# A change to a kernel

A Trainium2 kernel in Tile. Each change is traced through the code before it is run; then its result is given, and at the end why.

## The inputs

From the reference program:

~~~python
D_MODEL = 1024
BATCH = 1
SEQ = 1024
DEPTH = 4
DEC_BATCH = 8
DEC_SEQ = 4
PAST_LEN = 4096
PAGE_SIZE = 128
N_MIXERS = 3
N_LAYERS_A = (DEPTH + 2) // 3
N_LAYERS_B = (DEPTH + 1) // 3
N_LAYERS_C = DEPTH // 3
D_CONV = D_MODEL
CONV_A_WIDTH = 3
N_HEADS = 16
HEAD_DIM = D_MODEL // N_HEADS
N_KV = 2
HPG = N_HEADS // N_KV
D_ATT = N_HEADS * HEAD_DIM
CMP_BLOCK = 32
SLC_BLOCK = 64
CMP_PER_SLC = SLC_BLOCK // CMP_BLOCK
TOP_N = 16
N_LOCAL = 2
WINDOW = 512
Q_BLOCK = 32
NEG_INF = -1e30
FORCE = 1e9
D_RNN = D_MODEL
N_RG_BLOCKS = 4
RG_BLOCK = D_RNN // N_RG_BLOCKS
CONV_C_WIDTH = 4
RG_C = 8.0
ALPHA = (2 * DEPTH) ** 0.25
BETA = (8 * DEPTH) ** -0.25
LN_EPS = 1e-5
kernel_name = 'hybrid_conv_nsa_rglru_deepnorm_step'
~~~

The reference program's inputs, by name, type and shape:

~~~text
x_prompt: float32 [1, 1024, 1024]
x_sample: float32 [8, 4, 1024]
cache_nsa_kv: float32 [1, 320, 128, 4, 2, 64]
cache_nsa_win: float32 [1, 8, 512, 2, 2, 64]
state_conv_a: float32 [2, 8, 2, 1024]
state_lru_h: float32 [1, 8, 1024]
state_lru_conv: float32 [1, 8, 3, 1024]
page_table: int32 [8, 32]
ln_g: float32 [4, 1024]
ln_b: float32 [4, 1024]
a_w_in: float32 [2, 1024, 4096]
a_conv_w: float32 [2, 3, 1024]
a_w_out: float32 [2, 1024, 1024]
b_w_in: float32 [1, 1024, 2864]
b_w_cmp: float32 [1, 2, 32, 2, 64]
b_w_out: float32 [1, 1024, 1024]
c_w_in: float32 [1, 1024, 2048]
c_conv_w: float32 [1, 4, 1024]
c_conv_b: float32 [1, 1024]
c_w_a: float32 [1, 4, 256, 256]
c_b_a: float32 [1, 1024]
c_w_x: float32 [1, 4, 256, 256]
c_b_x: float32 [1, 1024]
c_lam: float32 [1, 1024]
c_w_out: float32 [1, 1024, 1024]
~~~

## The kernel

This version passes the check below. Parts that the changes do not touch are left out, as marked.

~~~python
import heapq
from contextlib import ExitStack, contextmanager
import numpy as np
import concourse.bass as bass
import concourse.tile as tile
from concourse import mybir
F32 = mybir.dt.float32
F32R = mybir.dt.float32r
I32 = mybir.dt.int32
AF = mybir.ActivationFunctionType
ALU = mybir.AluOpType
AX = mybir.AxisListType
PSUM = bass.MemoryType.PSUM
DRAM = bass.MemoryType.DRAM
P = 128
D = 1024
NCH = 8
TP = 1024
TS = 32
T = TP + TS
TC = 352
# ... lines 22 to 26 left out
LNW = 2112
DMA_SCRATCH = 2048
def shape_constants():
# ... lines 30 to 54 left out
    for pr in range(4):
        kb, kt = np.arange(TS) // 4, np.arange(TS) % 4
# ... lines 57 to 95 left out
    def bitcast(self, dt):
        return self.make(lambda r: r.bitcast(dt), self.idx, dtype=dt)
# ... lines 98 to 102 left out
    def rearrange(self, pat, **sizes):
        return self.make(lambda r: r.rearrange(pat, **sizes), regroup(self.idx, pat, sizes))
# ... lines 105 to 155 left out
    def tile(self, shape, dtype, name=None, tag=None, keep=False):
        if not self.rec.on:
            return self.pool.tile(list(shape), dtype, name=name or self.tag, tag=self.tag, bufs=self.bufs)
        if self not in self.rec.rings:
            self.rec.rings.append(self)
        t = Tile(self, tuple(shape), dtype, name or self.tag)
        t.keep = keep
        return View(t, None, None, np.arange(int(np.prod(shape[1:]))).reshape(shape[1:]), 0, shape[0], dtype)
# ... lines 164 to 173 left out
    def tile(self, shape, dtype, name, tag=None, bufs=1):
        tag = tag or name
        if tag not in self.rings:
            self.rings[tag] = Ring(self.rec, self.pool, tag, bufs)
        if bufs > 1 or not self.rec.on:
            return self.rings[tag].tile(shape, dtype, name)
        if tag not in self.views:
            self.views[tag] = self.rings[tag].tile(shape, dtype, name, keep=True)
        return self.views[tag]
# ... lines 183 to 189 left out
class Rec:
# ... lines 191 to 206 left out
        self.keys = {}
# ... lines 208 to 235 left out
    def add(self, eng, real, name, a, k):
        a, k = list(a), dict(k)
        rk, wk = k.pop("rk", ()), k.pop("wk", ())
        out = k.get("out", a[0] if a else None)
        outs = [x for x in (out, k.get("accum_out")) if isinstance(x, View)]
        ins = [x for x in a + list(k.values()) if isinstance(x, View) and not any(x is o for o in outs)]
        def fn():
            f = lambda x: x.real() if isinstance(x, View) else x
            getattr(real, name)(*[f(x) for x in a], **{q: f(x) for q, x in k.items()})
        return self.record(eng, name, self.cost(eng, name, a, k, out), fn, outs, ins, out, rk, wk, a, k)
# ... lines 246 to 305 left out
    def lay(self):
# ... lines 307 to 400 left out
        if len(order) != len(ops):
            done = {id(o) for o in order}
# ... lines 403 to 421 left out
class Trunk:
# ... lines 423 to 438 left out
        self.dp = self.pool("scratch", 1, space=DRAM)
# ... lines 440 to 458 left out
    def big(self, dt=F32, w=LNW):
        return self.bp.tile([P, LNW], dt, name="big")[:, 0:w]
# ... lines 461 to 465 left out
    def ct(self, w=512, dt=F32):
        return self.cc.tile([P, 512], dt, name="c")[:, 0:w]
# ... lines 468 to 491 left out
    def split(self, hi, lo, src, eng_hi="act", eng_lo="dve"):
        nc = self.nc
        if eng_hi == "act":
            nc.scalar.copy(hi, src)
        else:
            nc.vector.tensor_copy(hi, src)
        e = nc.vector if eng_lo == "dve" else nc.gpsimd
        e.tensor_sub(lo, src, hi.bitcast(F32))
# ... lines 500 to 535 left out
    def mm(self, pm):
        return pm.tile([P, 512], F32, name="mm", tag="mm")
    def aux(self, pm, dt=F32):
        return pm.tile([P, 512], dt, name="aux", tag="aux")
    def load_x(self, pm, first=()):
        nc, io = self.nc, self.io
        X = [self.view2(self.xt()) for _ in range(NCH)]
# ... lines 543 to 554 left out
        for grp in (toks[0:3], toks[3:6], toks[6:9]):
# ... lines 556 to 564 left out
    def out_phase(self, pm, wsrc, U, X, ln, lp, res=None, done={}, spill=None, final=None, nxt=()):
# ... lines 566 to 571 left out
        W = {}
# ... lines 573 to 681 left out
    def final_phase(self, pm, wsrc, U, X, ln, lp):
# ... lines 683 to 690 left out
        W, R, gb = {}, {}, []
# ... lines 692 to 708 left out
        def norm(j):
# ... lines 710 to 732 left out
            for h in range(2):
                for i in range(3):
                    r0 = 32 if i == 2 else 0
# ... lines 736 to 799 left out
    def layer_a(self, pm, a, X, lp, side=None, nxt=()):
# ... lines 801 to 803 left out
        U = [None] * NCH
# ... lines 805 to 817 left out
        for c in range(NCH):
# ... lines 819 to 822 left out
            W, hs, th = {}, {}, {}
# ... lines 824 to 916 left out
    def layer_c(self, pm, X, lp):
# ... lines 918 to 922 left out
        U = [None] * NCH
        def conv_in(c, js):
            if c not in UC:
                W = self.get_w(("c", c), lambda: self.load_w(win[:, c * P:(c + 1) * P], ("c", c)))
# ... lines 927 to 1014 left out
        def gate_out(c):
            h2, i = H[c // 2], c % 2
            W = self.load_w(win[:, D + c * P:D + (c + 1) * P], ("z", c))
# ... lines 1018 to 1044 left out
    def make_final(self, pm):
# ... lines 1046 to 1049 left out
        def final(c, j, d):
            for i, (o, n) in enumerate(((0, P), (P, P), (2 * P, 96))):
# ... lines 1052 to 1055 left out
                if c % 4 == 3:
                    r = self.ct(512)
# ... lines 1058 to 1062 left out
                    cs = slice((c // 4) * 512, (c // 4 + 1) * 512)
                    m = min(n, TP - t0)
# ... lines 1065 to 1068 left out
    def cache_setup(self, pm):
        nc, io = self.nc, self.io
        self.raw = self.dp.tile([NB, P, 8, 2, 4, P], F32, name="raw")
        self.kcd = self.dp.tile([P, NB, 256], F32, name="kcd")
        pt = self.cp.tile([NB, 32], I32, name="pt")
        nc.sync.dma_start(pt, io["page_table"])
        st = self.ct(512)
        self.cst("e4", st[:, 0:P])
        nc.vector.tensor_copy(st[0:NB, P:P + 32], pt)
        ps = self.aux(pm)
        nc.tensor.transpose(ps[0:32, 0:NB], st[0:NB, P:P + 32], self.idf[0:NB, 0:NB])
        nc.vector.tensor_copy(st[0:32, 256:256 + NB], ps[0:32, 0:NB])
        ps = self.aux(pm)
# ... lines 1082 to 1091 left out
    def compress(self, lp):
# ... lines 1093 to 1095 left out
        acc = self.big()[:, 0:2048].rearrange("p (b f) -> p b f", b=NB)
        for jg in range(8):
# ... lines 1098 to 1101 left out
            for b in range(NB):
                G = self.big()[:, 0:2048]
# ... lines 1104 to 1120 left out
    def rows_w(self, k2, c0, nw, pool):
        nc = self.nc
        w = (self.wp.tile([P, LNW], F32R, name="w", tag="w") if pool is self.wp else self.big(F32R))
        w = w[:, 0:4 * nw].rearrange("p (a k f) -> p a k f", a=2, k=2)
        st = self.wsl(2 * nw).rearrange("p (k f) -> p k f", k=2)
        nc.sync.dma_start(st, self.io["b_w_in"][0][k2 * 256:(k2 + 1) * 256, c0:c0 + nw].rearrange("(k p) f -> p k f", p=P))
        self.split(w[:, 0], w[:, 1], st, "act", "pool" if (c0, k2) in KLO else "dve")
        return w
    def kv_weights(self, half, k2):
        return self.rows_w(k2, D + 384 * half, 384 + 48 * half, self.wp if k2 < 3 else self.bp)
    def first_b(self):
        return [(("kv", 0, k2), lambda k2=k2: self.kv_weights(0, k2)) for k2 in range(4)]
    def q_stack(self, q, ps, c, sl, n):
        nc = self.nc
        g = c // 4
        rh, rl = slice(64 * g, 64 * g + 64), slice(64 - 64 * g, 128 - 64 * g)
        for hl in range(2):
            sc = -0.125 / float(SLOPES[2 * c + hl])
            src = ps[64 * hl:64 * hl + 64, 0:n]
            nc.scalar.activation(q[rh, hl, sl], src, AF.Copy, scale=sc)
            nc.vector.scalar_tensor_tensor(out=q[rl, hl, sl], in0=src, scalar=sc, in1=q[rh, hl, sl].bitcast(F32), op0=ALU.mult, op1=ALU.subtract)
    def q_tile(self):
        return self.bp.tile([P, LNW], F32R, keep=True)[:, 0:2048].rearrange("p (a n) -> p a n", a=2)
    def b_queries(self, pm, X, W, zs):
        nc = self.nc
        q0 = self.q_tile()
        qt = self.wsl(D)
        for h in range(2):
            ps = self.mm(pm)[0:TS]
            n = 0
            for k in range(NCH):
                w = W(h, k // 2)
                xh, xl = X[k][:, 0, TP:T], X[k][:, 1, TP:T]
# ... lines 1154 to 1157 left out
            if h == 0:
                for j in range(3):
                    ps = self.mm(pm)[:, 0:TC]
                    sl = slice(j * TC, (j + 1) * TC)
                    n = 0
                    for k in range(NCH):
                        w = W(0, k // 2)[:, :, k % 2, 0:P]
# ... lines 1165 to 1168 left out
                    self.q_stack(q0, ps, 0, slice(j * TC, min((j + 1) * TC, TP)), TC if j < 2 else 320)
                w = self.load_w(self.io["b_w_in"][0][:, 1840:1840 + P], slot=self.bp)
                for j in range(3):
                    ps = self.mm(pm)[:, 0:TC]
                    self.dense(ps, w, X, j)
                    th = self.ct(TC)
# ... lines 1175 to 1179 left out
        ps = self.aux(pm)[:, 0:256]
        for c in range(NCH):
            nc.tensor.transpose(ps[:, c * TS:(c + 1) * TS], qt[0:TS, c * P:(c + 1) * P], self.idf[0:TS, 0:TS])
        q2 = self.ct(512, F32R).rearrange("p (a c n) -> p a c n", a=2, c=NCH)
        v = ps.rearrange("p (c n) -> p c n", c=NCH)
        self.split(q2[:, 0], q2[:, 1], v, "act", "dve")
        return q2, q0
    def b_project(self, pm, X, bs, ds):
        nc, io = self.nc, self.io
# ... lines 1189 to 1195 stand in the diff
        GS = ds.tile([P, 48], F32, name="GSm")
        zs = bs.tile([P, TS], F32, name="zs")
        self.zd = self.dp.tile([NCH, P, T], F32, name="zd")
        wcm = self.ct(256)
        for q in range(4):
            nc.sync.dma_start(wcm[32 * q:32 * q + 32].rearrange("j (c f) -> j c f", c=2), io["b_w_cmp"][0].rearrange("c j g d -> j c (g d)"))
        eb = ds.tile([P, 60], F32, name="eb")
        self.cst("eb", eb)
        m31 = ds.tile([P, 1], F32, name="m31")
        self.cst("m31", m31)
        rows_p = io["o_nsa_rows_prompt"][0, 0].rearrange("t c g d -> t (c g d)")
        rows_s = io["o_nsa_rows_sample"][0].rearrange("b t c g d -> (b t) (c g d)")
# ... lines 1208 to 1221 stand in the diff
            if half == 0:
                pc = self.aux(pm)[0:32, 0:256]
                side = iter(())
                WQ = {(0, k2): self.rows_w(k2, 0, 512, self.bp) for k2 in range(4)}
            else:
                V = [kept()[:, 0:2048].rearrange("p (g t f) -> p g t f", g=2, t=8) for _ in range(2)]
            for g4 in ((0, 1, 2) if half == 0 else (2, 0, 1)):
# ... lines 1229 to 1232 left out
                for tt in tts:
                    t0 = tt * P if tt < 8 else T - P
                    ps = self.mm(pm)[:, 0:nw]
# ... lines 1236 to 1243 left out
                    kv = self.ct(nw)
# ... lines 1245 to 1253 left out
                    if tt < 8:
                        if half == 0:
                            nc.sync.dma_start(rows_p[t0:t0 + P, 0:384], kv)
                            pr = self.ct(256)
                            nc.gpsimd.tensor_mul(pr, kv[:, 0:256], wcm)
                            nc.tensor.matmul(pc, eb[:, 28 - 4 * tt:60 - 4 * tt], pr, start=tt == 0, stop=tt == 7)
                        else:
# ... lines 1261 to 1263 left out
                            for br, vc in ((0, 0), (1, 256)):
                                src = kv[:, vc:vc + P].rearrange("p (g d) -> p g d", g=2)
                                self.split(V[br][:, :, tt, 0:64], V[br][:, :, tt, 64:128], src, "dve", "pool")
                    else:
# ... lines 1268 to 1270 left out
                        else:
# ... lines 1272 to 1274 left out
                            vt = self.ct(256)
                            for br, vc in ((0, 0), (1, 256)):
                                nc.vector.tensor_copy(vt[0:32, br * P:(br + 1) * P], smp[:, vc:vc + P])
                                self.split(VN[:, br, 0], VN[:, br, 1], vt[0:32, br * P:(br + 1) * P], "dve", "dve")
                    kn.append(kv)
                kc0 = 256 if half == 0 else 128
                br = half
                off = 32 if br == 0 else 0
                ps = self.aux(pm)
                for i, tt in enumerate(tts):
                    nc.tensor.transpose(ps[:, i * P:(i + 1) * P], kn[i][:, kc0:kc0 + P], self.idf)
                if g4 < 2:
                    put_k(br, ps, off + g4 * 512, 512)
                else:
                    self.split(KN[:, br, 0], KN[:, br, 1], ps[:, 96:128], "act", "dve")
            if half == 0:
# ... lines 1291 to 1297 stand in the diff
                def wq(h, k2):
                    if (h, k2) not in WQ:
                        WQ[h, k2] = self.rows_w(k2, 512 * h, 512, self.bp)
                    return WQ[h, k2]
                q2, q0 = self.b_queries(pm, X, wq, zs)
        for _ in side:
            pass
        first = self.Dc["first"] = self.bp.tile([P, LNW], F32, keep=True)
        for t in range(2):
            self.decode_rows(first, t, 0)
        return dict(K=K, KL=KL, V=V, VC=VC, G=G, zs=zs), q0
    def scores(self, ps, QB, ks, pr, n):
        m = 0
        for s in range(2):
            kh, kl = ks[s]
            for a, k in ((0, kh), (0, kl), (1, kh)):
                self.nc.tensor.matmul(ps[:, 0:n], QB[:, a, 2 * pr + s], k, start=m == 0, stop=m == 5)
                m += 1
    def decode_gates(self, pm, GS, bs):
        nc = self.nc
        ghm = bs.tile([P, 16], F32, name="ghm")
        self.cst("ghm", ghm)
        sel = self.ct(512)
        self.cst("sel", sel)
        gm = bs.tile([32, 48], F32, name="gm")
        nc.vector.tensor_copy(gm, GS[96:128])
        GR = bs.tile([P, 4, 3], F32, name="GR")
        ps = self.aux(pm)
        for pr in range(4):
            nc.tensor.matmul(ps[:, pr * 48:(pr + 1) * 48], sel[0:32, pr * P:(pr + 1) * P], gm, start=True, stop=True)
        gt = self.ct(192)
# ... lines 1329 to 1334 left out
    def decode_prepare(self, pm, q2, GR, KN, VN, bs):
        nc, io = self.nc, self.io
        QB = self.bp.tile([P, LNW], F32R, keep=True)[:, 0:2048].rearrange("p (a b m) -> p a b m", a=2, b=NB)
        nc.gpsimd.memset(QB.bitcast(F32), 0.0)
        for a in range(2):
            for h in range(16):
                g, hh, r0 = h // 8, h % 8, 64 * (h % 2)
                src = q2[r0:r0 + 64, a, h // 2].rearrange("p (r s t) -> p r s t", r=4, s=2)
# ... lines 1343 to 1348 left out
        k3 = bs.tile([P, 384], F32, name="k3")
        a = COLS["cb"][0]
        nc.sync.dma_start(k3, io["cst"][:, a:a + 384])
        tab = self.bp.tile([P, LNW], F32, keep=True)
# ... lines 1353 to 1360 left out
        for pr in range(SEL0):
            yield from self.decode_select(pm, pr, self.ct)
    def decode_select(self, pm, pr, ct):
# ... lines 1364 to 1366 left out
        kcn = ct(512).rearrange("p (s f) -> p s f", s=2)
# ... lines 1368 to 1371 left out
        kk = ct(512, F32R).rearrange("p (a n) -> p a n", a=2)
        self.split(kk[:, 0], kk[:, 1], tp[:, 0:256], "act", "dve")
        ps = self.aux(pm)
        self.scores(ps, QB, [(kk[:, 0, s * P:(s + 1) * P], kk[:, 1, s * P:(s + 1) * P]) for s in range(2)], pr, P)
        sc = ct(512)
# ... lines 1377 to 1382 left out
        ps = self.aux(pm)
# ... lines 1384 to 1406 left out
    def decode(self, stack, pm, B, OS):
        nc, io, rec, Dc = self.nc, self.io, self.rec, self.Dc
        QB, PC, SDM, GR, KN, VN = (Dc[k] for k in ("QB", "PC", "SDM", "GR", "KN", "VN"))
        big = lambda n: Ring(rec, self.bp.pool, "big", n, bufs=self.bp.n)
        rS, rK, rX = big(DN[0]), big(DN[1]), big(DN[2])
# ... lines 1412 to 1417 left out
        bS, bO, bK = pm.part("mm", DN[3]), pm.part("mm", 2), pm.part("mm", 3 - DN[3])
        aux = lambda: self.aux(pm)
        kin, vin, A = {}, {}, [dict() for _ in range(4)]
        def fetch(store, t, c):
            if t % 2 == 0 and t // 2 not in store:
                store[t // 2] = rK.tile([P, LNW], F32)
            return self.decode_rows(store[t // 2], t, c)
        def begin(p):
            a = A[p]
# ... lines 1427 to 1429 left out
            a["S"] = [rS.tile([P, LNW], F32)[:, 0:2048].rearrange("p (g f) -> p g f", g=4) for _ in range(2)]
            for br in range(2):
                ps = aux()
                self.scores(ps, QB, [(KN[:, br, 0], KN[:, br, 1])] * 2, p, TS)
                nc.vector.tensor_tensor_reduce(out=SN[:, 32 * br:32 * br + 32], in0=ps[:, 0:TS], in1=Dc["ntm"][:, 32 * p:32 * p + 32], scale=1.0,
                                               scalar=3e38, op0=ALU.add, op1=ALU.min, accum_out=st[:, 8 + br:9 + br])
# ... lines 1436 to 1462 left out
        def weights(p):
            rec.shift = DSH["weights"]
            a = A[p]
# ... lines 1466 to 1477 left out
        def exps(p, i):
            rec.shift = DSH["exps"]
            st = A[p]["st"]
            f = A[p]["S"][i // 2][:, 2 * (i % 2):2 * (i % 2) + 2].rearrange("p g f -> p (g f)")
            nc.scalar.activation(f, f, AF.Exp, bias=st[:, 11:12], scale=-1.0, accum_out=st[:, 12 + i:13 + i])
        def blocks(ws, vs, cols, n=P):
# ... lines 1484 to 1486 left out
            for i, w in enumerate(ws):
# ... lines 1488 to 1493 left out
            for s in range(2):
                for i in range(k):
                    O, c = cur["O"][s], cur["n"]
                    nc.tensor.matmul(O[:, cols:cols + 256], pt[0:n, i, s].rearrange("p a r -> p (a r)"), vs[s][i], start=c[s] == 0, stop=c[s] == 38)
                    c[s] += 1
        cur = {}
        def value_unit(p, u):
            a = A[p]
# ... lines 1502 to 1505 left out
            if u == 0:
                cur["O"], cur["n"] = [bank(bO) for _ in range(2)], [0, 0]
# ... lines 1508 to 1510 left out
                self.split(vc[:, :, 0], vc[:, :, 1], kcn, "act", "pool")
                blocks([PC[:, p]], [[vc[:, s].rearrange("p a f -> p (a f)")] for s in range(2)], 0)
                for br in range(2):
                    v = VN[:, br].rearrange("p a f -> p (a f)")
                    blocks([SN[:, 512 + 32 * br:544 + 32 * br]], [[v], [v]], 0 if br else 256, 32)
            rec.shift = DSH["vals"]
            v = rX.tile([P, LNW], F32R)[:, 0:2048].rearrange("p (s j a f) -> p s j a f", s=2, j=4, a=2)
# ... lines 1518 to 1524 left out
        def finish(p):
            rec.shift = DSH["fin"]
            st = A[p]["st"]
# ... lines 1528 to 1534 left out
            for s in range(2):
                O = cur["O"][s]
                nc.scalar.copy(os_[:, s], O[:, 0:256])
                nc.vector.scalar_tensor_tensor(out=os_[:, s], in0=O[:, 256:512], scalar=st[:, 24 + s:25 + s], in1=os_[:, s], op0=ALU.mult, op1=ALU.add)
# ... lines 1539 to 1553 left out
        for t in range(36 + LAG):
            rec.shift = DSH["sel"]
            for k, g in enumerate(sel):
# ... lines 1557 to 1575 left out
    def prompt_attention(self, ctx, B, q0, OS, ud, bs, wout, res):
        nc = self.nc
        K, KL, V, VC, G = B["K"], B["KL"], B["V"], B["VC"], B["G"]
# ... lines 1579 to 1587 left out
        slot = [self.big(), self.big(), self.wp.tile([P, LNW], F32, name="w", tag="w")]
        posm = slot[0][:, 0:NPOS]
        self.cst("posm", posm)
        X = []
        ring = [t[:, 0:1696] for t in slot[1:]] + [pp.tile([P, 1696], F32, name=f"pr{i}") for i in range(2)]
        rest = [slot[0][:, NPOS + i * TC:NPOS + (i + 1) * TC] for i in range(2)] + [t[:, 1696:1696 + TC] for t in slot[1:]]
        rest.append(pp.tile([P, TC], F32, name="prest"))
        NR, NHL = 4, 4
        ofs, wst, tht = rest[0:2], rest[2:4], rest[4]
        zt = pp.tile([P, 2 * P], F32, name="zt")
        Q = {0: q0}
        O2 = psO.tile([P, 512], F32, name="O")[:, 0:256]
        plan = Plan(OFF)
        add = plan.add
        cnt = {"A": 0, "T": 0, "HL": 0, "wst": 0}
# ... lines 1603 to 1619 stand in the diff
            sl = float(SLOPES[h])
# ... lines 1621 to 1628 stand in the diff
            pos = posm[:, S0 + 1024 - n:S0 + 1024]
            def fa():
                A = x["A"] = psS.tile([P, 2, 512], F32, name="A")
                if not wide:
                    mm(A[:, 0, 0:n + 32], 0, 0, n + 32)
                else:
                    mm(A[:, 0, 0:c0 + w], 0, 32 - c0, 32 + w)
                    mm(A[:, 1, 0:w], 0, 32 + w, 32 + n)
            def fb():
                A = x["B"] = psS.tile([P, 2, 512], F32, name="A")
                if W <= 512:
                    mm(A[:, 0, 0:W], 1, w0, n)
                else:
                    mm(A[:, 0, 0:320], 1, w0, w0 + 320)
                    mm(A[:, 1, 0:320], 1, w0 + 320, n)
                if c0 == 0:
                    mm(A[:, 0, 320:352], 0, 0, 32)
# ... lines 1646 to 1649 left out
            def ta():
                A = x["A"]
                x["st"] = bs.tile([P, 9], F32, name="ast", tag="ast", bufs=NR)
                if not wide:
                    ttr(S[:, 32:32 + n], A[:, 0, 32:32 + n], pos, 1)
                else:
                    f = A.rearrange("p a b -> p (a b)")
                    ssl = f[:, c0:c0 + 2 * (512 - c0)].rearrange("p (a b) -> p a b", a=2)[:, :, 0:w]
                    ttr(S[:, 32:32 + n].rearrange("p (a b) -> p a b", a=2), ssl, pos.rearrange("p (a b) -> p a b", a=2), 1)
                if c0:
                    tcmp(A[:, 0, 0:32])
            def tb():
                A = x["B"]
                if not c0:
                    tcmp(A[:, 0, 320:352])
                if W <= 512:
                    ttr(S[:, 1056:1056 + W], A[:, 0, 0:W], pos, 2)
                else:
                    ttr(S[:, 1056:1696].rearrange("p (a b) -> p a b", a=2), A[:, :, 0:320],
                        slot[0][:, W0:W0 + 2048].rearrange("p (a b) -> p a b", a=2)[:, :, 0:320], 2)
            def fin(k, a, m):
                st = x["st"]
                nc.scalar.activation(S[:, a:a + m], S[:, a:a + m], AF.Exp, bias=st[:, k:k + 1], scale=-1.0, accum_out=st[:, 3 + k:4 + k])
            def norm(k, a, m):
                st = x["st"]
                nc.gpsimd.tensor_scalar(S[:, a:a + m], S[:, a:a + m], G[:, i, 16 * k + h:16 * k + h + 1], st[:, 6 + k:7 + k], op0=ALU.mult, op1=ALU.mult)
# ... lines 1676 to 1684 stand in the diff
            add("r", "DVE", 90, t, lambda: nc.vector.reciprocal(x["st"][:, 6:9], x["st"][:, 3:6]), r=[ps, pc, pw], w=[("st", s)])
            add("n0", "POOL", 354, t, lambda: norm(0, 0, 32), r=[("st", s)], w=[pc])
            add("n1", "POOL", n * .833 + 327, t, lambda: norm(1, 32, n), r=[("st", s)], w=[ps])
            add("n2", "POOL", W * .833 + 327, t, lambda: norm(2, 1056, W), r=[("st", s)], w=[pw])
        def pv(k, c, i):
            g = c // 4
            blocks = [(0, 0)] + [(1, kb) for kb in range(i + 1)] + [(2, kb) for kb in range(max(0, i - 4), i + 1)]
            slots = [(ty, kb, hl) for ty, kb in blocks for hl in range(2)]
            groups = [slots[a:a + 4] for a in range(0, len(slots), 4)]
            Ss = [ring[(2 * k + q) % NR] for q in range(2)]
            O = O2
            total = len(slots)
            done = [0]
            def tr(x, grp):
                tp = x["tp"] = psT.tile([P, 512], F32, name="T")
                for b, (ty, kb, hl) in enumerate(grp):
                    S = Ss[hl]
                    o = (0, 32 + kb * P, 1056 + kb * P - max(0, (i + 1) * P - 640))[ty]
                    nc.tensor.transpose(tp[:, b * P:(b + 1) * P], S[:, o:o + P], self.idf)
            def hi(x, n):
                x["H"] = self.ct(512, F32R)
                nc.scalar.copy(x["H"][:, 0:n], x["tp"][:, 0:n])
            def lo(x, n):
                x["L"] = self.ct(512, F32R)
                nc.vector.tensor_sub(x["L"][:, 0:n], x["tp"][:, 0:n], x["H"][:, 0:n].bitcast(F32))
# ... lines 1710 to 1719 stand in the diff
                x = {}
                n = len(grp) * P
                d = d0 + PVB * y / len(groups)
                keys = set()
                for ty, kb, hl in grp:
                    keys.add(("S", (2 * k + hl) % NR, ty))
                    if ty == 0:
                        keys.add(("S", (2 * k + hl) % NR, 1))
                kt, kh = nxt("T", 2), nxt("HL", NHL)
# ... lines 1729 to 1735 stand in the diff
            ll = o.bitcast(F32R)
            def half():
                for hl in range(2):
                    nc.scalar.copy(of[64 * hl:64 * hl + 64, 0:P], O[64:128, hl * P:(hl + 1) * P])
            def adds():
                for hl in range(2):
                    rs = slice(64 * hl, 64 * hl + 64)
                    nc.vector.tensor_add(o[rs], O[0:64, hl * P:(hl + 1) * P], of[rs, 0:P])
            ko, kp = ("of", k % 2), ("zp", k % 2)
            z = zt[:, k % 2 * P:(k % 2 + 1) * P]
            add("half", "ACT", 320, dn, half, r=[("O", 0)], w=[ko])
            add("adds", "DVE", 404, dn, adds, r=[("O", 0)], w=[ko])
            add("zin", "DMA", 200, dn, lambda: nc.sync.dma_start(z, zd[c][:, i * P:(i + 1) * P]), r=[("zd", c)], w=[kp])
            emit_u(c, i * P, P, o, z, hh, ll, dn, ko, kp, lambda: of[:, 0:256].rearrange("p (a n) -> p a n", a=2))
        U = [None] * NCH
        def emit_u(c, t0, n, o, z, hi, lo, due, ko, kz, src):
            if c == NCH - 1:
                def part(a):
                    if U[c] is None:
                        U[c] = self.big(F32R)
# ... lines 1756 to 1763 left out
            add("uo", "DMA", 200, due, lambda: nc.sync.dma_start(ud[c][:, :, t0:t0 + n].bitcast(F32), src()), r=[ko], w=[("ud", c)])
        jobs = [x for c in range(1, NCH) for x in (("q", c), ("z", c))]
        nf = 12 * len(jobs)
        def weights(k, due, w, src, gate):
            for i in range(4):
# ... lines 1769 to 1771 left out
                def h(i=i, st=st):
                    if i == 0:
                        w["tile"] = self.wp.tile([P, LNW], F32R, name="w", tag="w")
# ... lines 1775 to 1780 left out
                add("Wd", "DMA", 400, d, lambda st=st, part=part: nc.sync.dma_start(st, part), w=[kp], after=gate(d - 3))
                add("Wh", "ACT", 270, d, h, r=[kp], w=[("W", k % 2)])
                add("Wl", "POOL", 690, d, l, r=[kp], w=[("W", k % 2)])
        def job(k, ty, c):
            col = (1840 if ty == "z" else 0) + c * P
            w = {}
            due = lambda s: FOFF + (12 * k + s) * FSPAN / nf
            def gate(d):
                t = int(d - FAHEAD)
                return [ttr_last[t]] if t in ttr_last else []
            weights(k, due, w, win[:, col:col + P], gate)
            if ty == "q":
                Q[c] = None
            for j in range(3):
                x = {}
                sl = slice(j * TC, (j + 1) * TC)
                def quarter(a, x=x, sl=sl):
                    if a == 0:
                        x["ps"] = psD.tile([P, 512], F32, name="D")[:, 0:TC]
                        x["g"] = self.dense_steps(x["ps"], w["t"], X, sl)
# ... lines 1801 to 1807 stand in the diff
                    rh, rl = slice(64 * g, 64 * g + 64), slice(64 - 64 * g, 128 - 64 * g)
                    n = TC if j < 2 else 320
                    cs = slice(j * TC, j * TC + n)
                    for hl in range(2):
                        sc = -0.125 / float(SLOPES[2 * c + hl])
                        def qh(j=j, hl=hl, sc=sc, x=x, n=n, cs=cs):
                            if j == 0 and hl == 0:
                                Q[c] = self.q_tile()
                            nc.scalar.activation(Q[c][rh, hl, cs], x["ps"][64 * hl:64 * hl + 64, 0:n], AF.Copy, scale=sc)
                        def ql(hl=hl, sc=sc, x=x, n=n, cs=cs):
                            q = Q[c]
                            nc.vector.scalar_tensor_tensor(out=q[rl, hl, cs], in0=x["ps"][64 * hl:64 * hl + 64, 0:n], scalar=sc,
                                                           in1=q[rh, hl, cs].bitcast(F32), op0=ALU.mult, op1=ALU.subtract)
                        add("qh", "ACT", 350, d, qh, r=[("D", 0)], w=[("Q", c, j, hl)] + ([("Qt", c % 2)] if j == 0 and hl == 0 else []))
                        add("ql", "DVE", 440, d, ql, r=[("D", 0), ("Q", c, j, hl)], w=[("Q", c)])
                else:
                    kp, th = "th", tht
                    def zl(x=x, th=th):
                        nc.vector.scalar_tensor_tensor(out=th, in0=th, scalar=1.0, in1=x["ps"], op0=ALU.add, op1=ALU.mult)
                    add("zt", "ACT", 344, d, lambda x=x, th=th: nc.scalar.activation(th, x["ps"], AF.Tanh, scale=0.5), r=[("D", 0)], w=[kp])
                    add("zl", "DVE", 440, d, zl, r=[("D", 0)], w=[kp])
                    add("zo", "DMA", 200, d, lambda th=th, sl=sl: nc.sync.dma_start(zd[c][:, sl], th), r=[kp], w=[("zd", c)])
                    if j == 2:
                        us = bs.tile([P, 2, TS], F32R, name="us", tag=f"us{c % 2}", bufs=1)
                        emit_u(c, TP, TS, OS[:, c], th[:, 320:352], us[:, 0], us[:, 1], d, ("us", c % 2), kp, lambda: us.bitcast(F32))
        fs = []
        jobs_done = 0
        us = bs.tile([P, 2, TS], F32R, name="us", tag="us0", bufs=1)
        emit_u(0, TP, TS, OS[:, 0], B["zs"], us[:, 0], us[:, 1], 2, ("us", 0), "zs", lambda: us.bitcast(F32))
        for k, (c, i) in enumerate([(c, i) for c in range(NCH) for i in TORDER.get(c, range(8))]):
# ... lines 1838 to 1843 left out
            for hl in range(2):
                smax(2 * k + hl, 2 * c + hl, i)
# ... lines 1846 to 1848 left out
        for c in range(2):
            weights(len(jobs) + c, lambda s, c=c: OUT0 - 2 + 4 * c + s / 6, WO[c], wout[:, c * P:(c + 1) * P], lambda d: [])
        def fetch_u(c, j):
            if j == 0:
                U[c] = self.big(F32R)
            sl = slice(j * TC, (j + 1) * TC)
            nc.sync.dma_start(self.view2(U[c])[:, :, sl].bitcast(F32), ud[c][:, :, sl].bitcast(F32))
        for n, (j, c) in enumerate([(j, c) for j in range(3) for c in range(NCH - 1)]):
            t = min(OUT1 + n * OUTE, 127)
            add("Uld", "DMA", 1000, t, lambda c=c, j=j: fetch_u(c, j), r=[("ud", c)], w=[("U", c, j)], after=fs[-1:] + [ttr_last[int(t)]])
        def fetch_x(n, c, j):
            if n == 0:
                Y["t"] = self.big()
# ... lines 1862 to 1866 left out
        for n, (c, j) in enumerate(OUTS):
            x = {}
            add("Uld", "DMA", 400, OUT0 + n / 8, lambda n=n, c=c, j=j: fetch_x(n, c, j), w=[("Y", n)], after=fs[-1:])
            tiles = ([("u7", t) for t in range(0, TP, P) if t < (j + 1) * TC and t + P > j * TC] + ([("u7", TP)] if j == 2 else []))
            def quarter(a, x=x, c=c, j=j):
                if a == 0:
                    x["ps"] = psD.tile([P, 512], F32, name="D")[:, 0:TC]
                    x["g"] = self.dense_steps(x["ps"], WO[c]["t"], late, slice(j * TC, (j + 1) * TC))
# ... lines 1875 to 1881 stand in the diff
        E = mybir.EngineType
        with self.tc.manual_schedule(engines={E.PE, E.Activation, E.DVE, E.Pool}):
            plan.run()
        return U, [w["tile"] for w in WO], Y.pop("t", None)
    def layer_b(self, pm, X, bs, ds):
        OS = bs.tile([P, NCH, TS], F32, name="OS")
        B, q0 = self.b_project(pm, X, bs, ds)
        B.update(OS=OS, q0=q0)
        return B
    def attend(self, B, bs, wout, res):
        nc = self.nc
        real = lambda x: [y.real() for y in x] if isinstance(x, list) else x.real()
        B = {k: real(v) for k, v in B.items()}
        ud = self.dp.tile([NCH, P, 2, T], F32R, name="ud")
        self.rec.forget()
        with ExitStack() as c2:
            self.work(c2, 0, 8)
            return self.prompt_attention(c2, B, B["q0"], B["OS"], ud, bs, wout, res)
    def resume(self, left):
        us, ws, y = left
        for c, w in enumerate(ws):
            self.pre[(1, "out", c)] = self.wp.adopt(w)[:, 0:2048].rearrange("p (a k f) -> p a k f", a=2, k=8)
        U = [self.view2(self.bp.adopt(u)) for u in us]
        done = {}
        if y is not None:
            y = self.bp.adopt(y)
            done = {cj: y[:, n * TC:(n + 1) * TC] for n, cj in enumerate(OUTS)}
        return U, done
# ... lines 1910 to 1912 left out
OUT0, OUTD, OUT1, OUTE = 119.07, 2.4, 114, 0.993
OUTS = ((0, 0), (0, 1), (1, 0), (1, 1))
# ... lines 1915 to 1927 left out
AHEAD = ({"stat": -33.4, 'norm': -141.0, 'w': -1.4},
         {"stat": 26.1, 'norm': -40.6, 'w': -4.3, 'gate': -3.5, 'scan': -32.5, 'conv': -54.1})
# ... lines 1930 to 1935 left out
DSH = dict(sel=7.1, kin=-11.8, begin=-11.6, keys=2.2, score=-10.9, turn=30.4, pv=-26.1, vin=-88.9, first=-37.1, vals=-23.0,
# ... lines 1937 to 1939 left out
OFF = {"A": -0.5, "ta": -0.21, "B": -0.28, "tb": 1.93, "e1": 0.54, "e2": 0.5, "r": 1.92, "n0": -0.55, "n1": 0.7, "n2":
       0.8, "T": 2.4, "H": 0.59, "L": 2, "M": 3.64, "half": 1.41, "adds": 3.35, "zin": 2.81, "um": 4.21, "uh": 5.62,
       "ul": 2.1, "uo": 5, "Wd": -1, "Wh": 0.33, "F": -1.7, "qh": -1.74, "ql": -4.05, "zl": 2.6, "yo": 1.58, "Uld":
       -1.0, "zt": 0.33, "Wl": 0.03, "Xld": 0.82, "Fo": 1.08}
class Plan:
    LAT = {("PE", "ACT"): 200, ("PE", "DVE"): 205, ("ACT", "DVE"): 141, ("ACT", "POOL"): 159, ("ACT", "PE"): 150,
           ("DVE", "ACT"): 192, ("DVE", "PE"): 275, ("DVE", "POOL"): 157, ("POOL", "PE"): 180, ("POOL", "DVE"): 150, ("POOL", "ACT"): 75}
    def __init__(self, off):
        self.off = off
        self.ops, self.wr, self.rd = [], {}, {}
    def add(self, kind, eng, cost, due, fn, r=(), w=(), after=()):
        n = len(self.ops)
        deps = set(after)
        for k in r:
            if k in self.wr:
                deps.add(self.wr[k])
        for k in w:
            if k in self.wr:
                deps.add(self.wr[k])
            deps.update(self.rd.get(k, ()))
        for k in r:
            self.rd.setdefault(k, []).append(n)
        for k in w:
            self.wr[k], self.rd[k] = n, []
        self.ops.append([eng, cost, due + self.off.get(kind, 0.0), fn, sorted(deps)])
        return n
    def run(self):
# ... lines 1967 to 1970 left out
        for i, o in enumerate(ops):
            for d in o[4]:
                out[d].append(i)
        avail = {e: [] for e in ("PE", "ACT", "DVE", "POOL", "DMA")}
        free = {e: 0.0 for e in avail}
        for i, o in enumerate(ops):
            if not left[i]:
                avail[o[0]].append(i)
        order, bus = [], 0.0
        while True:
# ... lines 1981 to 1993 left out
            if e == "DMA":
# ... lines 1995 to 1998 left out
            order.append(i)
            for k in out[i]:
                ke = ops[k][0]
                lat = 0 if ke == e and e != "DMA" else self.LAT.get((e, ke), 150)
                ready[k] = max(ready[k], end + lat)
                left[k] -= 1
                if not left[k]:
                    avail[ke].append(k)
# ... lines 2007 to 2013 left out
    def tile(self, shape, dtype, name, tag):
        return self.rings[tag].tile(shape, dtype, name)
# ... lines 2016 to 2018 left out
def trunk(ctx, tc, io, layers="ABCA"):
    k = Trunk(ctx, tc, io)
    k.setup()
    def banks(stack, name, mm=5, aux=3, **kw):
        return Banks(k.rec, k.pool(name, 1, stack, space=PSUM), dict(mm=mm, aux=aux, **kw))
# ... lines 2024 to 2028 left out
    with ExitStack() as c0:
        bs = k.small(c0)
        if layers[0] == "A":
            with ExitStack() as c1:
                ds = k.small(c1)
                pm = banks(c1, "pm_0")
                with ExitStack() as c2:
                    lp = k.small(c2)
                    k.work(c2, 4, 8)
                    with k.part():
                        X = k.load_x(pm, k.first_a(0))
# ... lines 2040 to 2045 left out
                        U = k.layer_a(pm, 0, X, lp, side, k.first_out(0, io["a_w_out"][0]))
                        k.out_phase(pm, io["a_w_out"][0], U, X, 0, lp, final=None if fin else k.make_final(pm),
                                    spill=xd if hasb else None, nxt=k.first_b() if hasb else ())
                        if hasb:
                            B = k.layer_b(pm, X, bs, ds)
# ... lines 2051 to 2056 left out
    with ExitStack() as c1:
# ... lines 2058 to 2062 left out
        with k.part():
            if hasb:
                U, done = k.resume(left)
                X = [k.view2(k.xt()) for _ in range(NCH)]
                k.out_phase(pm, io["b_w_out"][0], U, X, 1, lp, res=xd, done=done, spill=xc if fin != 1 else None, final=k.make_final(pm) if fin == 1 else None, nxt=() if fin == 1 else k.first_c())
            else:
                X = k.load_x(pm)
                k.params(pm)
            if fin != 1:
                U = k.layer_c(pm, X, lp)
                last = layers[-1] == "C"
                k.out_phase(pm, io["c_w_out"][0], U, X, 2, lp, res=xc if hasb else None, final=k.make_final(pm) if last else None, nxt=() if last else k.first_a(1))
                if not last:
                    U = k.layer_a(pm, 1, X, lp, nxt=k.first_out(3, io["a_w_out"][1]))
# ... lines 2077 to 2103 left out
~~~

## The check

Each version is built for the chip and then run in the instruction-level simulator with its race detector on. The run must end, and the outputs must be finite and agree with the reference within bounds. A version can fail by a data race, a semaphore race, a deadlock, NaN or inf, wrong values, a read of memory that it has not written, or a refusal by the build. The simulator fills memory that was never written with NaN and refuses most reads of bytes that still belong to an earlier tile. Tile gives a tile its slot at its first write; tiles of one tag take their slots in the order in which the code first writes them, while other ready work may be reordered; a deadlock over slots is found when the kernel is built.

## Change 1, to the kernel above

~~~diff
--- before.py
+++ after.py
@@ -1189,7 +1189,9 @@
         kept = lambda: self.bp.tile([P, LNW], F32R, keep=True)
         K = [kept().rearrange("p (g n) -> p g n", g=2) for _ in range(2)]
         KL = kept().rearrange("p (b n) -> p b n", b=2)
-        VC = bs.tile([32, 2, P], F32R, name="VC")
+        VC = bs.tile([P, 2, P], F32R, name="VC")
+        nc.gpsimd.memset(VC.bitcast(F32), 0.0)
+        self.kl1 = self.dp.tile([64, 2, LNW // 2], F32R, name="kl1")
         KN = ds.tile([P, 2, 2, TS], F32R, name="KN")
         VN = ds.tile([32, 2, 2, P], F32R, name="VN")
         G = bs.tile([P, 8, 48], F32, name="G")
@@ -1208,14 +1210,19 @@
         win_p = io["o_nsa_win_prompt"][0, 0].rearrange("t c g d -> t (c g d)")
         win_s = io["o_nsa_win_sample"][0].rearrange("b t c g d -> b t (c g d)")
         def put_k(br, ps, g0, n):
-            off = 32 if br == 0 else 0
             for g in range(2):
                 kd = K[br]
                 r0, r1 = slice(64 * g, 64 * g + 64), slice(64 - 64 * g, 128 - 64 * g)
                 sl = slice(g0, g0 + n)
                 nc.scalar.copy(kd[r0, g, sl], ps[r0, 0:n])
                 nc.scalar.copy(kd[r1, g, sl], ps[r0, 0:n])
-                nc.vector.tensor_sub(KL[r0, br, sl], ps[r0, 0:n], kd[r0, g, sl].bitcast(F32))
+                if g == 0:
+                    for r in (r0, r1):
+                        nc.vector.tensor_sub(KL[r, br, sl], ps[r0, 0:n], kd[r0, g, sl].bitcast(F32))
+                else:
+                    t = self.ct(n, F32R)
+                    nc.vector.tensor_sub(t[r0], ps[r0, 0:n], kd[r0, g, sl].bitcast(F32))
+                    nc.sync.dma_start(self.kl1[:, br, sl].bitcast(F32), t[r0].bitcast(F32))
         for half in range(2):
             nw = 384 + 48 * half
             Wk = [self.get_w(("kv", half, k2), lambda: self.kv_weights(half, k2)) for k2 in range(4)]
@@ -1291,7 +1298,7 @@
                 kc = self.ct(256)
                 nc.vector.tensor_copy(kc[0:32], pc)
                 v = kc[0:32, P:256].rearrange("p (g d) -> p g d", g=2)
-                self.split(VC[:, :, 0:64], VC[:, :, 64:128], v, "dve", "dve")
+                self.split(VC[0:32, :, 0:64], VC[0:32, :, 64:128], v, "dve", "dve")
                 ps = self.aux(pm)
                 nc.tensor.transpose(ps[:, 0:32], kc[0:32, 0:P], self.idf[0:32, 0:32])
                 put_k(0, ps, 0, 32)
@@ -1603,17 +1610,23 @@
         def nxt(k, n):
             cnt[k] += 1
             return (k, (cnt[k] - 1) % n)
-        mmc = lambda n: max(n, 128) / 2.4 + 3
+        mmc = lambda n: 2 * n / 2.26 + 30
         ttr_last = {}
         def fetch_in(c):
             X.append(self.view2(self.xt()))
             nc.sync.dma_start(X[c].bitcast(F32), self.xs[c].bitcast(F32))
         for c in range(NCH):
             add("Xld", "DMA", 3000, XD + c / 8, lambda c=c: fetch_in(c), w=[("X", c)])
+        low = {0: KL}
+        def fetch_low():
+            low[1] = self.big(F32R).rearrange("p (b n) -> p b n", b=2)
+            for r in (slice(0, 64), slice(64, P)):
+                for br, n in ((0, TP + 32), (1, TP)):
+                    nc.sync.dma_start(low[1][r, br, 0:n].bitcast(F32), self.kl1[:, br, 0:n].bitcast(F32))
+        add("Xld", "DMA", 1500, 2, fetch_low, w=["low"])
         def smax(t, h, i):
             g, hl, c = h // 8, h % 2, h // 2
             S = ring[t % NR]
-            kr = slice(64 * g, 64 * g + 64)
             n = (i + 1) * P
             W = min(n, 640)
             w0 = n - W
@@ -1621,8 +1634,8 @@
             x = {}
             def mm(o, br, a, b):
                 q = Q[c]
-                nc.tensor.matmul(o, q[:, hl, i * P:(i + 1) * P], K[br][:, g, a:b], start=True, stop=False)
-                nc.tensor.matmul(o, q[kr, hl, i * P:(i + 1) * P], KL[kr, br, a:b], start=False, stop=True)
+                for m, k in enumerate((K[br][:, g, a:b], low[g][:, br, a:b])):
+                    nc.tensor.matmul(o, q[:, hl, i * P:(i + 1) * P], k, start=m == 0, stop=m == 1)
             wide = n + 32 > 512
             w = n // 2
             c0 = 32 if not wide or w + 32 <= 512 else 0
@@ -1676,9 +1689,10 @@
             s = t % NR
             pc, ps, pw = ("S", s, 0), ("S", s, 1), ("S", s, 2)
             ka, kb = nxt("A", 2), nxt("A", 2)
-            add("A", "PE", 2 * (n + c0) / 2.4 + 12, t, fa, r=[("Q", c)], w=[ka])
+            keys = [("Q", c)] + (["low"] if g else [])
+            add("A", "PE", mmc(n + c0), t, fa, r=keys, w=[ka])
             ttr_last[t] = add("ta", "DVE", n / .96 + 77 + (110 if c0 else 0), t, ta, r=[ka], w=[ps] + ([pc] if c0 else []))
-            add("B", "PE", 2 * (W + 32 - c0) / 2.4 + 12, t, fb, r=[("Q", c)], w=[kb])
+            add("B", "PE", mmc(W + 32 - c0), t, fb, r=keys, w=[kb])
             add("tb", "DVE", W / .96 + 77 + (0 if c0 else 110), t, tb, r=[kb], w=[pw] + ([] if c0 else [pc]))
             add("e1", "ACT", n * .833 + 280, t, lambda: fin(1, 32, n), w=[ps])
             add("e2", "ACT", W * .833 + 280 + 306, t, lambda: (fin(0, 0, 32), fin(2, 1056, W)), w=[pc, pw])
@@ -1710,10 +1724,9 @@
             def mm(x, grp):
                 for y in range(0, len(grp), 2):
                     ty, kb, _ = grp[y]
-                    kk = 32 if ty == 0 else P
                     v = VC[:, g] if ty == 0 else V[ty - 1][:, g, kb]
                     for M in (x["H"], x["L"]):
-                        nc.tensor.matmul(O, v[0:kk], M[0:kk, y * P:(y + 2) * P], start=done[0] == 0, stop=done[0] == total - 1)
+                        nc.tensor.matmul(O, v, M[:, y * P:(y + 2) * P], start=done[0] == 0, stop=done[0] == total - 1)
                         done[0] += 1
             d0 = 2 * k
             for y, grp in enumerate(groups):
@@ -1729,7 +1742,7 @@
                 add("T", "PE", 109 * len(grp), d, lambda x=x, grp=grp: tr(x, grp), r=sorted(keys), w=[kt])
                 add("H", "ACT", n * .833 + 55, d, lambda x=x, n=n: hi(x, n), r=[kt], w=[kh])
                 add("L", "DVE", n / .96 + 70, d, lambda x=x, n=n: lo(x, n), r=[kt], w=[kh])
-                add("M", "PE", 109 * len(grp), d, lambda x=x, grp=grp: mm(x, grp), r=[kh], w=[("O", 0)])
+                add("M", "PE", 120 * len(grp), d, lambda x=x, grp=grp: mm(x, grp), r=[kh], w=[("O", 0)])
             dn = d0 + PVB
             of = ofs[k % 2]
             hh, o = of[:, 0:P].bitcast(F32R), of[:, P:256]
@@ -1801,7 +1814,7 @@
                     next(x["g"], None)
                 for a in range(4):
                     d = due(4 * j + a)
-                    fs.append(add("F", "PE", 895, d, lambda a=a, q=quarter: q(a), r=[("W", k % 2), ("X", 2 * a), ("X", 2 * a + 1)], w=[("D", 0)], after=gate(d)))
+                    fs.append(add("F", "PE", 966, d, lambda a=a, q=quarter: q(a), r=[("W", k % 2), ("X", 2 * a), ("X", 2 * a + 1)], w=[("D", 0)], after=gate(d)))
                 d = due(4 * j + 4)
                 if ty == "q":
                     g = c // 4
@@ -1875,7 +1888,7 @@
                 next(x["g"], None)
             for a in range(4):
                 keys = [("W", (len(jobs) + c) % 2), ("U", 2 * a, j), ("U", 2 * a + 1, j)] + (tiles if a == 3 else [])
-                add("Fo", "PE", 895, OUT0 + OUTD * (n + a / 4), lambda a=a, q=quarter: q(a), r=keys, w=[("D", 0)])
+                add("Fo", "PE", 966, OUT0 + OUTD * (n + a / 4), lambda a=a, q=quarter: q(a), r=keys, w=[("D", 0)])
             def out(x=x, c=c, j=j):
                 nc.vector.scalar_tensor_tensor(out=Y[c, j], in0=Y[c, j], scalar=ALPHA, in1=x["ps"], op0=ALU.mult, op1=ALU.add)
             add("yo", "DVE", 440, OUT0 + OUTD * (n + 1), out, r=[("D", 0)], w=[("Y", n)])
~~~

### Trace

1. Hunks in order.
 - Hunk 1: `VC` grows from 32 to 128 partitions and gets a gpsimd memset. DRAM scratch `kl1` [64, 2, 1056] F32R is new.
 - Hunk 2: `put_k` writes `KL` on both partition halves for g = 0. For g = 1 it goes through `self.ct(n, F32R)` and a DMA to `kl1`.
 - Hunk 3: the split into `VC` is limited to rows 0:32.
 - Hunk 4: `mmc` changes. `low = {0: KL}` and `fetch_low` are added, the latter taking one `big` tile and four DMAs. `kr` goes.
 - Hunk 5: the second score matmul contracts 128 rows with `low[g]`.
 - Hunk 6: new costs, and key "low" for g = 1.
 - Hunk 7: the PV matmul drops `kk` and uses all 128 rows for type 0.
 - Hunks 8 to 10: cost numbers of M, F and Fo.

2. `VC`. The memset is recorded first, `VC.bitcast(F32)` over [128, 2, 128]. The split later writes `VC[0:32, :, 0:64]` and `VC[0:32, :, 64:128]`. Could the zero fill land after the values? Both accesses name the same tile and overlap in rows 0:32, so the write order is a dependency. Rows 32:128 keep zeros. The fill through an F32 bitcast has the form used for `QB`, whose zeros also feed F32R matmuls. A [32, ...] tile already reserves its bytes on every partition, so there is no growth.

3. `put_k`, g = 0: r0 = 0:64, r1 = 64:128. `KL[r, br, sl]` is written twice from `ps[r0]` and `kd[r0]`. One input is PSUM and one is SBUF, so no pair of SBUF inputs can start in different quadrants. The second write leaves at partition 64 while its inputs start at 0, the same shape as `q[rl...]` in `q_stack`. The read of `kd[r0, g, sl]` follows the ScalarE copy of those bytes.

4. `put_k`, g = 1: r0 = 64:128. `t[r0]` has 64 rows by n columns, and n is 32 or 512, inside the [P, 512] tile. The DMA reads exactly `t[r0]`. Column ranges for br 0: 0:32, 32:544, 544:1056. For br 1: 0:512, 512:1024. `LNW // 2` is 1056, so the last br 0 write ends exactly at the edge. Rows 0:63 of `kl1` receive the values of `t` rows 64:127, which is head dimension 0:63. The `c` ring at this point holds `wcm`, up to four `kv` that the transposes are done with, and `t`. In program order that is a small live count, although the ring's depth lies in left-out lines.

5. `fetch_low` copies `kl1[:, br, 0:n]` with n = 1056 for br 0 and 1024 for br 1 into rows 0:64 and 64:128. Every byte it reads was written in step 4. Does anything order it after those writes? They were recorded and emitted in the projection part. `attend` comes afterwards, and `kl1` is a tile of the DRAM pool, tracked like `zd` and `ud`. The Trainium skill's page on DMA says that only the completion semaphore orders a dependent DMA, and that semaphore is generated from this tracked dependency. The two source reads of one DRAM range do not conflict.

6. Readers of `low[1]`. For g = 1 (c = 4 to 7), `keys` carries "low", which `fetch_low` writes and which is added to the plan before any `smax`. The dictionary lookup `low[g]` happens when the plan calls `mm`, after the fetch function has run. For g = 0, `low[0]` is `KL`, real by then through `B`.

7. Ranges read by the scores.
 - First, i = 0: n = 128, not wide, c0 = 32. fa reads br 0 columns 0:160; fb reads br 1 0:128.
 - Middle, i = 4: n = 640, w = 320, w + 32 = 352, c0 = 32. fa reads 0:352 and 352:672.
 - Last, i = 7: n = 1024, w = 512, c0 = 0. fa reads 32:544 and 544:1056, fb reads br 1 384:704 and 704:1024, then br 0 0:32.
 
 All are covered for both groups, and each output is at most 512 columns.

8. Meaning. For g = 0, q has its high part in rows 0:64 and its low part in 64:128. `K[br][:, g]` has the high key in both halves, so product one is (qh + ql)·kh. Product two is now (qh + ql)·kl, formerly qh·kl. For g = 1 the q halves are swapped, but `low[1]` carries kl in both halves at matching head dimensions. The result is slightly more exact. Start and stop fall on m = 0 and m = 1, one group per region as before.

9. PV, type 0: `M` now supplies 128 rows of the transposed `S[:, 0:128]`. Columns 32:127 are softmax numbers of branch 1. Are they always written and finite? The smallest n is 128, so `S[:, 32:160]` is written, and the key `("S", ..., 1)` is added for type 0. `VC` rows 32:127 are zero, so the product is zero. H and L already covered the whole group width. Matmuls per job remain `len(slots)`: two per pair of slots, so the stop index still matches.

10. `big` slots, the main doubt. `low[1]` is one more tile from early in the attention until c = 7. Visible `bp` tiles live in the middle: K 2, KL 1, V 2, `slot` 2, Q 2, hence 9, now 10. If `xt()` shares the ring, the 8 X tiles make it 17, now 18. At the end, U[0..6] are fetched from t = 114 beside K, V, slots, Q[7], U[7] and Y: 2 + 2 + 2 + 1 + 1 + 7 + 1 = 16, plus formerly KL = 17. KL has no reader after c = 3 now, so `low[1]` takes its place there and that peak does not grow. The middle does grow by one. Were the ring 17 deep and shared, Q[1] could not get a slot while Q[0] is read, and the build would find a deadlock. The depth and `xt` lie in left-out lines. The projection itself holds X 8, K 2, KL, four `WQ`, `q0`, a `load_w` tile in `bp` and the kv weight at k2 = 3, around 17 or 18 under the same sharing. That leans towards room.

11. Plan costs. `mmc`, 966 and 120 only move the emission order. Dependencies are still added in the same program order, and the new read of `low[1]` has a key. PSUM tags and key counts are unchanged. Is `kr` used elsewhere? No printed line does; `off` in `put_k` was unused there.

12. Weighing. Arithmetic, coverage and ordering close. The riskiest new access is the read of `low[g][:, br, a:b]`, closed by `add("Xld", "DMA", 1500, 2, fetch_low, w=["low"])` with `keys`. The remaining risk is a slot deadlock from the extra `big` tile, which the printed lines do not show. The forecast is a pass.

Verdict before the run: it passes the check (chance of passing: 76 in 100).

### Result

The version passed the check. It also gave the right result on a Trainium2 chip.

## Why change 1 passed

A near version produced NaN or inf:

~~~text
NonfiniteError: kl1_96 has 2048 nan elements, 1.5151515151515151%
~~~

From that version to this one:

~~~diff
--- before.py
+++ after.py
@@ -1622,5 +1622,6 @@
             low[1] = self.big(F32R).rearrange("p (b n) -> p b n", b=2)
             for r in (slice(0, 64), slice(64, P)):
-                nc.sync.dma_start(low[1][r, :, 0:TP + 32].bitcast(F32), self.kl1[:, :, 0:TP + 32].bitcast(F32))
+                for br, n in ((0, TP + 32), (1, TP)):
+                    nc.sync.dma_start(low[1][r, br, 0:n].bitcast(F32), self.kl1[:, br, 0:n].bitcast(F32))
         add("Xld", "DMA", 1500, 2, fetch_low, w=["low"])
         def smax(t, h, i):
~~~

The easiest place to break is the trip of the g = 1 low part through DRAM. `kl1` is [64, 2, 1056], since `LNW // 2` is 1056, but the two branches do not fill it equally. Branch 0 writes columns 0:32, then 32:544 and 544:1056. Branch 1 has `off` = 0 and writes only 0:512 and 512:1024. Columns 1024:1056 of branch 1 are never written.

The line that keeps the read inside written bytes is `for br, n in ((0, TP + 32), (1, TP)):`. The near version fetched `self.kl1[:, :, 0:TP + 32]`, both branches to 1056. Its gap is 64 rows by 32 columns, 2048 elements out of 64 · 2 · 1056 = 135168, which is 1.515 %. The message gives exactly that count and share for `kl1_96`.

The deciding rule is the check's own: never-written memory is NaN, and a DMA that reads it fails. No score reads that gap: branch 1 spans in `fb` end at `n`, at most 1024. The near version on a chip is not run.

The consumers hold too. `low[1]` is written under the key "low", which the g = 1 score steps read. Rows 32:127 of `VC` are zeroed by `nc.gpsimd.memset(VC.bitcast(F32), 0.0)` and meet finite weights.

The trace in hindsight. The forecast was right. Step 5 decided it, with the write ranges of step 4: it set `n` = 1056 and 1024 against the columns `put_k` fills. It did not dwell on the unequal widths, the point where the near version failed. Step 7 showed that no score reads branch 1 past column 1024. Step 10 rested on the left-out depth of the `big` ring and on `xt`, and weighed a guess about sharing; the pass settles that the build finds room for the extra tile. Step 4 left the depth of the `c` ring open, and the pass settles that as well.

To carry over. When data is staged through a scratch tensor whose parts are filled to different lengths, compare the read range of each part with the writes of that part. A copy over the common maximum reads never-written bytes even if no later instruction uses them.
